# A change to a kernel

A Trainium2 kernel in raw Bass. Each change is traced through the code before it is run; then its result is given, and at the end why.

## The inputs

From the reference program:

~~~python
D_MODEL = 1024
BATCH = 1
SEQ = 512
DEPTH = 2
N_POOL_LAYERS = DEPTH // 2
N_ATTN_LAYERS = DEPTH - N_POOL_LAYERS
POOL_WINDOWS = (2, 4, 8, 16)
N_POOL_GROUPS = len(POOL_WINDOWS)
POOL_GROUP_DIM = D_MODEL // N_POOL_GROUPS
BRANCHES = ((128, 1), (512, 4), (2048, 16))
N_BRANCHES = len(BRANCHES)
HEAD_DIM = 64
N_HEADS = D_MODEL // HEAD_DIM
D_ATTN = N_HEADS * HEAD_DIM
ATTN_BLOCK = 128
D_FF = 2816
CONV_WIDTH = 3
EPS = 1e-6
ADA_SCALE = 0.5
CHUNK = 64
HEAD_DIM_2 = 128
MIX_WIDTH = D_MODEL
RET_WIDTH = MIX_WIDTH // 2
SB_WIDTH = MIX_WIDTH - RET_WIDTH
N_RET_HEADS = RET_WIDTH // HEAD_DIM_2
N_SB_HEADS = SB_WIDTH // HEAD_DIM_2
D_FF_2 = ((8 * D_MODEL // 3 + 255) // 256) * 256
SB_BLOCK = 128
ROPE_BASE = 10000.0
IN_WIDTHS = (RET_WIDTH, RET_WIDTH, RET_WIDTH, RET_WIDTH, SB_WIDTH, SB_WIDTH, SB_WIDTH)
IN_WIDTH = sum(IN_WIDTHS)
IN_SPLITS = tuple(int(c) for c in np.cumsum(IN_WIDTHS)[:-1])
_drawn_inputs = setup_inputs
def setup_inputs(seed=0):
    out = dict(first_inputs(seed))
    for name, value in second_inputs(seed + 1).items():
        if name != "x":
            out[name + "_2"] = value
    return out
def setup_inputs(seed=0):
    import zlib
    import numpy as np
    out = dict(_drawn_inputs(seed))
    spreads = {}
    factors = {'kv_norm_g': 4.282,
     'kv_ada_b': 5.988,
     'ffn_conv_b': 6.619,
     'ret_norm_g_2': 5.876,
     'sb_norm_g_2': 3.352,
     'norm2_g_2': 3.292,
     'final_g_2': 2.865}
    for name, (base, spread) in spreads.items():
        noise = np.random.default_rng([zlib.crc32(name.encode()), seed]).standard_normal(out[name].shape)
        drawn = base * np.exp(spread * noise) if base else spread * noise
        out[name] = __import__('jax').numpy.asarray(drawn.astype(out[name].dtype))
    for name, factor in factors.items():
        out[name] = (out[name] * factor).astype(out[name].dtype)
    return out
~~~

## The kernel

This version passes the check below. Parts that the changes do not touch are left out, as marked.

~~~python
import math
import numpy as np
import concourse.bass as bass
from concourse import mybir
F32 = mybir.dt.float32
F32R = mybir.dt.float32r
ALU = mybir.AluOpType
ACT = mybir.ActivationFunctionType
AX_X = mybir.AxisListType.X
D, S, F, KC, FC, HC = 1024, 512, 2816, 8, 22, 11
NEG = -1.0e30
EPS = 1e-6
# ... lines 13 to 18 left out
def plan():
# ... lines 20 to 42 left out
    shift, scale = ada("ada_w", 0, 0, list(range(8))), ada("ada_w", 0, 8, list(range(8, 16)))
# ... lines 44 to 52 left out
    first = ffn(("ffn_w_up", 0), ("ffn_w_up", FC), "ffn_w_down", 0)
# ... lines 54 to 127 left out
POOL0, FFN0, ATT0, WO0, FFN1, IN0, OUT0, FFN2, IN1, OUT1, FFN3 = (0, 17, 77, 149, 157, 217, 245, 253, 313, 341, 349)
# ... lines 129 to 132 left out
RES = {"pool": 0, FFN0: 11, WO0: 30, FFN1: 41, OUT0: 57, FFN2: 65, OUT1: 81, FFN3: 89}
# ... lines 134 to 151 left out
def mm_at(t):
    if t in POOL_IN:
        return 5 + POOL_IN.index(t)
    return t + 1 if t < 4 else 15 if t in POOL_GRP else t + 7
def banks():
    every, n, of = (0, 1, 2, 3, 4, 5, 6), 0, {}
    def take(key, among=every):
        nonlocal n
        n += 1
        of[key] = among[n % len(among)]
# ... lines 162 to 169 left out
        for key, n in zip(keys, among):
# ... lines 171 to 176 left out
    for t in range(FFN0 + 3, ATT0 - 3):
        take(t)
    place(halves(ATT0 - 3, 2, "norm2") + list(range(ATT0, ATT0 + 3)), (5, 6, 0, 1, 5, 6, 7, 2, 3, 4))
    for t in range(ATT0 + 3, WO0):
        take(t, (0, 1))
    for t in range(WO0, WO0 + 3):
        take(t, (0, 1, 4))
    for t in range(WO0 + 3, FFN1 - 3):
        take(t, (2, 3, 5, 6, 7))
    place(halves(FFN1 - 3, 3, "norm3") + list(range(FFN1, FFN1 + 3)), (0, 1, 2, 3, 4, 5, 7, 6, 0, 1))
    for t in range(FFN1 + 3, IN0):
        take(t)
# ... lines 189 to 197 stand in the diff
    return of
def blocks(m):
    return (1 if m == 0 else 2), (1 if m < 2 else 2)
# ... lines 201 to 207 left out
def turn_banks():
    order = []
# ... lines 210 to 222 left out
BANK = banks()
# ... lines 224 to 227 left out
        self.engine, self.met = engine, {}
    def wait_ge(self, sem, value):
        if value > self.met.get(id(sem), 0):
            self.engine.wait_ge(sem, value)
            self.met[id(sem)] = value
class Core:
    def __init__(self, nc, stream, cd, colsd, xt, basd, attd, retd, out):
# ... lines 235 to 241 left out
        self.H1H, self.H1L = at("H1H", 18432, 4096, F32R), at("H1L", 35072, 4096, F32R)
# ... lines 243 to 248 left out
        self.PS = [nc.alloc_psum_tensor(f"PS{i}", [128, 512], F32) for i in range(8)]
# ... lines 250 to 287 left out
        self.HH, self.HL = at("H2Hc", 115456, 4096, F32R), at("H2Lc", 132096, 4096, F32R)
        self.RT = at("RT", 148480, 3072)
        self.Q = [at(f"Q{i}", 160768 + 2048 * i, 512) for i in range(3)]
        self.K = [at(f"K{i}", 166912 + 2048 * i, 512) for i in range(3)]
        self.G = [at(f"G{i}", 173056 + 2048 * i, 512) for i in range(2)]
        self.W = [at("WS", 177152, 2048), at("WR", 219136, 2048)]
        self.CT, self.MU = at("CT", 227328, 4), at("MU", 227392, 16)
        self.TMP = {"k": at("TMP0", 185344, 512), "q": at("TMP1", 187392, 512)}
        self.AA, self.SPL = at("AA", 189440, 1280), at("SPL", 194560, 1280)
        self.SPH, self.SPO = at("SPH", 199680, 1280, F32R), at("SPO", 204800, 1280, F32R)
        self.KR = at("KR", 209920, 256, F32R)
        self.OB = [at(f"OB{i}", 210944 + 2048 * i, 512) for i in range(2)]
        self.OC = [at(f"OC{i}", 215040 + 2048 * i, 512) for i in range(2)]
        self.ONES = self.ONE128[:, :]
        self.IDENT, self.STRICT, self.MEANS = self.BAS[:, 0:128], self.BAS[:, 384:512], self.BAS[:, 512:576]
        self.ONE, self.EPSC = self.KON[:, 0:1], self.KON[:, 1:2]
# ... lines 304 to 313 left out
        self.hi, self.lod, self.mm = sem("hi"), sem("lod"), sem("mm")
# ... lines 315 to 318 left out
        self.res, self.xh, self.xl = sem("res"), sem("xh"), sem("xl")
# ... lines 320 to 325 left out
        self.qk, self.vf, self.vt, self.vv, self.s1, self.b4, self.ex, self.nd = (
            sem(n) for n in ("qk", "vf", "vt", "vv", "s1", "b4", "ex", "nd"))
# ... lines 328 to 330 left out
        self.kr, self.turn, self.tmp1, self.tmp2, self.rot, self.sinp, self.rq = (
            sem(n) for n in ("kr", "turn", "tmp1", "tmp2", "rot", "sinp", "rq"))
        self.sexp, self.mx, self.sqk, self.g0 = (sem(n) for n in ("sexp", "mx", "sqk", "g0"))
        self.vw, self.turned, self.ct, self.ws, self.wr = (sem(n) for n in ("vw", "turned", "ct", "ws", "wr"))
        self.zr, self.rd, self.ro, self.oo_r, self.rsq, self.gs = (
            sem(n) for n in ("zr", "rd", "ro", "oo_r", "rsq", "gs"))
        self.zs, self.abs, self.lnp, self.spl, self.zf, self.msk, self.sph, self.spo = (
            sem(n) for n in ("zs", "abs", "lnp", "spl", "zf", "msk", "sph", "spo"))
        self.lat, self.laf, self.wex, self.wst, self.so, self.oo_s, self.ssq = (
            sem(n) for n in ("lat", "laf", "wex", "wst", "so", "oo_s", "ssq"))
        self.fmm, self.fln, self.frs, self.fy, self.fg, self.fh, self.fl = (
            sem(n) for n in ("fmm", "fln", "frs", "fy", "fg", "fh", "fl"))
# ... lines 343 to 347 left out
    def mod(self, first, n=8):
# ... lines 349 to 368 left out
def chunk(buf, k):
    return buf[:, 512 * k:512 * k + 512]
# ... lines 371 to 376 left out
def residue(ap, r, n):
    return ap[:, 0:128 * n].rearrange("p (m r j) -> p m r j", r=4, j=32)[:, :, r, :]
def apart(ap, m, g):
# ... lines 380 to 388 stand in the diff
    return buf[:, :].rearrange("p (h y d) -> p y h d", h=4, y=4)[:, y]
def pe_program(c):
    nc, q = c.nc, Queue(c.nc.tensor)
    PS = c.PS
    free = {}
    def vacate(b):
        if b in free:
            q.wait_ge(*free[b])
    def mm(out, weights, moving, start, stop):
        return nc.tensor.matmul(out, weights, moving, start=start, stop=stop, skip_group_check=True)
# ... lines 399 to 403 left out
    def gemm(t, H, L, ready, freed, mid=None, order=None):
        b, n = BANK[t], UNITS[TILES[t][0]][2][TILES[t][1]][3]
        order = order or tuple(range(n))
# ... lines 407 to 415 left out
        free[b] = freed
# ... lines 417 to 425 left out
        free[b] = freed
    def group(t0, inputs, freed, order=tuple(range(8)), split=4, hook=None):
        for n, k in enumerate(order[:split]):
            for x in range(3):
                H, L, ready = inputs[x]
                if n == 0:
                    q.wait_ge(*c.low(t0 + x))
                    vacate(BANK[t0 + x])
                q.wait_ge(*ready(k))
                three(PS[BANK[t0 + x]][:, :], t0 + x, 128 * k, chunk(H, k), chunk(L, k), n == 0, False)
                if hook:
                    hook(3 * n + x)
        for x in range(3):
            H, L, ready = inputs[x]
            for k in order[split:]:
                q.wait_ge(*ready(k))
                ins = three(PS[BANK[t0 + x]][:, :], t0 + x, 128 * k, chunk(H, k), chunk(L, k), False, k == order[-1])
            ins.then_inc(c.mm, 1)
            free[BANK[t0 + x]] = freed[x]
# ... lines 445 to 448 left out
    def norm(v, b):
# ... lines 450 to 454 left out
        mm(PS[b][:, :], c.ONES, c.squared(v, 7)[:, :], False, True).then_inc(c.nmm, 1)
        free[b] = (c.nln, NORMN[v] + 1)
    def half_norm(v, b, part):
# ... lines 458 to 461 left out
        mm(PS[b][:, 0:256], c.ONES, part_of(c.squared(v, 7), 0, part), False, True).then_inc(c.nmm, 1)
        free[b] = (c.nln, NORMN[v] + 1 + part)
    def halves(t, H, L, v, bank, first, order=None):
        n = UNITS[TILES[t][0]][2][TILES[t][1]][3]
        order = order or tuple(range(n))
# ... lines 467 to 479 left out
    def entry(t0, H, L, ready, v, bank, freed):
        def some(x, part, k):
# ... lines 482 to 507 left out
    def split(first):
# ... lines 509 to 517 left out
        ins = mm(PS[b][:, :], c.ONES, chunk(c.PM, k), k == 0, k == 7)
    ins.then_inc(c.nmm, 1)
    free[b] = (c.nln, 1)
# ... lines 521 to 536 left out
        free[x] = (c.pu, x + 1)
# ... lines 538 to 552 left out
    for n in range(5):
        gemm(9 + n, c.H1H, c.H1L, lambda k: (c.gol, late_first.index(k) + 1), (c.res, RES["pool"] + n + 1),
             order=late_first)
# ... lines 556 to 591 left out
        free[b] = (c.vv, 3 * p + x + 1)
    def scores(p, m):
        i, u = p % 2, 4 * p + m
        QT, KT = c.QT[i], c.KT[i]
        n, w = blocks(m)
        q.wait_ge(c.qk, 6 * p + 6)
        for hh in range(2):
            po, b = slice(64 * hh, 64 * hh + 64), 2 + hh
            vacate(b)
            mm(PS[b][:, 0:128 * n], QT[po, 128 * m:128 * m + 128], KT[po, 128 * (m + 1 - n):128 * m + 128], True, True)
        for g in (1, 2):
            for r in range(4):
                for hh in range(2):
                    po, o = slice(64 * hh, 64 * hh + 64), 512 * g + 128 * m + 32 * r
                    out = apart(PS[2 + hh][32 * r:32 * r + 32, :], m, g)
                    keys = residue(KT[po, 512 * g:512 * g + 512], r, 2 * w)
                    ins = mm(out, QT[po, o:o + 32], keys, False, True)
                    if g == 2 and r == 3:
                        ins.then_inc(c.s1, 1)
                        free[2 + hh] = (c.b4, 2 * u + hh + 1)
    def turn_p(p, m):
        u = 4 * p + m
        n, w = blocks(m)
        tiles = [c.SB[u % 2][:, 512 * hh + 128 * x:512 * hh + 128 * x + 128] for x in range(n, n + w) for hh in range(2)]
        tiles += [c.SB[u % 2][:, 512 * hh + 128 * x:512 * hh + 128 * x + 128] for hh in range(2) for x in range(n)]
        q.wait_ge(c.nd, 2 * u + 2)
        for x in range(sets(m)):
            b = TURN["p", u, x]
            vacate(b)
            turn4(b, tiles[4 * x:4 * x + 4], c.tr)
            free[b] = (c.ptd, turned(u + 1)[1]) if x else (c.pta, u + 1)
    def values(p, i):
        u, VV = 4 * p + 2 * i, c.VV[p % 2]
        both = c.PT[:, :].rearrange("p (i n) -> p i n", i=2)
        w = blocks(2 * i)[1]
        q.wait_ge(c.pta, u + 2)
        q.wait_ge(c.ptd, turned(u + 2)[1])
        q.wait_ge(c.vv, 3 * p + 1 + w)
        vacate(5)
        for j in range(2):
            m = 2 * i + j
            n = blocks(m)[0]
            for x in range(n):
                for hh in range(2):
                    o, t = 128 * (m + 1 - n + x) + 64 * hh, 1024 * j + direct(m, hh, x)
                    mm(PS[5][64 * hh:64 * hh + 64, 128 * j:128 * j + 128], VV[:, o:o + 64], c.PT[:, t:t + 128],
                       j == x == 0, False)
        for x in range(w):
            for r in range(4):
                for hh in range(2):
                    o, t = 512 * (x + 1) + 128 * r + 64 * hh, dilated(hh, x) + 32 * r
                    out = PS[5][64 * hh:64 * hh + 64, 0:256].rearrange("p (i n) -> p i n", i=2)
                    ins = mm(out[:, :, 32 * r:32 * r + 32], VV[:, o:o + 64], both[:, :, t:t + 32], False, x == w - 1)
        ins.then_inc(c.pv, 1)
        free[5] = (c.ot, 2 * p + i + 1)
    for t in range(72):
        p, x = divmod(t, 9)
        if p and x in (0, 2, 4, 7):
            turn_p(p - 1, {0: 0, 2: 1, 4: 2, 7: 3}[x])
        elif p and x in (3, 8):
            values(p - 1, x // 8)
        def mid(k):
            if k == 2:
# ... lines 655 to 657 left out
                    turn_v(p, 0)
                if x == 7:
# ... lines 660 to 665 stand in the diff
        if PAIR_TILES[x][2] == "q":
            gemm(ATT0 + t, c.H1H, c.H1L, hq, freed, mid)
        else:
            gemm(ATT0 + t, c.AH, c.AL, hkv, freed, mid)
# ... lines 670 to 702 stand in the diff
        h = 4 * l + x
        vacate(5)
        q.wait_ge(c.wr, 4 * l + 4)
        for y in range(4):
            q.wait_ge(c.rd, 4 * h + y + 1)
            o = 512 * x + 128 * y
            ins = mm(PS[5][:, 128 * y:512], c.W[1][:, o:o + 128], c.AA[:, OFF[y]:OFF[y] + WID[y]],
                     y == 0, y == 3)
        ins.then_inc(c.ro, 1)
        free[5] = (c.oo_r, h + 1)
# ... lines 713 to 752 stand in the diff
        turn4(7, [c.SG[:, 128 * y:128 * y + 128] for y in range(4)], c.turned)
        free[7] = (c.ct, l + 1)
    def value_tiles(l, t0, kind):
        for j in range(4):
# ... lines 757 to 760 left out
            elif kind == 0 and j == 3:
                factor(l)
            for y, b in enumerate(VBK[kind]):
                if j == 0:
                    vacate(b)
                for i in range(2):
                    k = 2 * j + i
                    q.wait_ge(*split(16 * l)(k))
# ... lines 769 to 778 left out
    def both():
        norm(4, 7)
        q.wait_ge(c.ssum2, 7)
        vacate(6)
        mm(PS[6][:, :], c.ONES, c.SG[:, :], True, True).then_inc(c.nmm2, 1)
        free[6] = (c.t0, 1)
    for l, first, out, f, ffn0 in ((0, IN0, OUT0, 2, FFN2), (1, IN1, OUT1, 3, FFN3)):
        value_tiles(l, first, 0)
        value_tiles(l, first + 4, 1)
        for t in range(20):
            x, ph = divmod(t, 5)
            if x and ph == 1:
# ... lines 791 to 808 stand in the diff
            gemm(first + 8 + t, c.H1H, c.H1L, split(16 * l), freed, mid)
        s3(l, 3)
# ... lines 811 to 813 left out
        def hook(n):
            if n == 3:
                finish(l, 3, 0)
                r2(l, 3)
# ... lines 818 to 824 stand in the diff
    half_norm(8, BANK["last"], 1)
def act_program(c):
    nc, q = c.nc, Queue(c.nc.scalar)
    PS = c.PS
# ... lines 829 to 831 left out
    def act(out, src, fn=ACT.Copy, **kw):
        return nc.scalar.activation(out, src, fn, **kw)
    def prep(t):
        nonlocal made
        while made <= min(t, NTILE - 1):
            u, j = TILES[made]
            o, n = sum(words(x) for x in UNITS[u][2][:j]), words(UNITS[u][2][j])
            q.wait_ge(c.raw[PLACE[u] % 2], 16 * (PLACE[u] // 2 + 1))
            q.wait_ge(c.mm, mm_at(made - 3) if made >= SPLIT + 3 else mm_at(3))
            act(c.WH[made % 3][:, 0:n], c.RAW[PLACE[u] % 2][:, o:o + n]).then_inc(c.hi, 1)
            made += 1
    def square(v, k, second=False):
        if second:
# ... lines 845 to 847 left out
            act(out[:, :], c.xk(k), ACT.Square, scale=c.cols("final_g", k)).then_inc(c.sq2, 1)
# ... lines 849 to 857 left out
        act(c.squared(v, k)[:, :], c.xk(k), ACT.Square, scale=1.0).then_inc(c.sq, 1)
    def half_square(v, k, part, first):
        q.wait_ge(c.res, first + nth(v, k, part))
        q.wait_ge(c.nmm, NORMN[v])
        q.wait_ge(c.ssum, SUMN[v] + (added(v, k - 2, part) if k - 2 >= 8 - HALVED[v] else k - 2))
        act(part_of(c.squared(v, k), 0, part), part_of(c.XT, k, part), ACT.Square, scale=1.0).then_inc(c.sq, 1)
    def root(v, b, out):
        q.wait_ge(c.nmm, NORMN[v] + 1)
        q.wait_ge(c.kon, 1)
        act(out[:, :], PS[b][:, :], ACT.Ln, bias=c.EPSC, scale=1.0 / D).then_inc(c.nln, 1)
        q.wait_ge(c.nln, NORMN[v] + 1)
        act(out[:, :], out[:, :], ACT.Exp, scale=-0.5).then_inc(c.nrs, 1)
    def half_root(v, b, out, part):
        q.wait_ge(c.nmm, NORMN[v] + 1 + part)
        out = part_of(out, 0, part)
        act(out, PS[b][:, 0:256], ACT.Ln, bias=c.EPSC, scale=1.0 / D).then_inc(c.nln, 1)
        q.wait_ge(c.nln, NORMN[v] + 1 + part)
        act(out, out, ACT.Exp, scale=-0.5).then_inc(c.nrs, 1)
# ... lines 876 to 879 left out
    def high(a, v, gains, shift):
        def make(part, k):
# ... lines 882 to 884 left out
            act(part_of(c.H1H, k, part), c.NORM[v]["T"][e % 3][:, 0:256], ACT.Identity,
                scale=c.AB[:, gains + k:gains + k + 1], bias=c.mod(shift + k, 1)).then_inc(c.nh, 1)
# ... lines 887 to 909 left out
    def split_x(k, gains, freed):
        q.wait_ge(c.mm, freed)
        act(chunk(c.H1H, k), c.xk(k), scale=gains[:, k:k + 1]).then_inc(c.xh, 1)
# ... lines 913 to 917 left out
    for k in range(8):
        q.wait_ge(c.d_x[k // 2], 16)
        act(chunk(c.PM, k), c.xk(k), ACT.Square).then_inc(c.sq, 1)
# ... lines 921 to 925 left out
    for i, n in enumerate(POOLED):
        b = n - 3 if i < 5 else BANK[POOL_IN[n]]
        q.wait_ge(c.mm, 4 if i < 5 else mm_at(POOL_IN[n]))
# ... lines 929 to 933 left out
    for e, g in enumerate(GROUPS):
        for d in range(2):
            n = 2 * g + d
            q.wait_ge(c.mm, mm_at(POOL_IN[2]) + 2 * e + d + 1)
            act(chunk(c.H1H, n), PS[BANK["grp", d, g]][:, :], scale=c.cols("pool_scale", n)).then_inc(c.goh, 1)
# ... lines 939 to 942 left out
    def ffn(f, t0, v=None, late=None, gains=None):
# ... lines 944 to 947 left out
        for half in range(2):
            for jj in range(HC):
# ... lines 950 to 956 left out
                if f < 2:
                    q.wait_ge(c.mm, mm_at(ta))
                    q.wait_ge(c.gl, n - 2 if jj > 1 else 0)
                    act(c.Y[f][i][:, :], PS[BANK[ta]][:, :], ACT.Identity,
                        scale=c.cols("ffn_conv_w", f * 66 + 44 + j), bias=c.cols("ffn_conv_b", f * 22 + j)
# ... lines 962 to 969 left out
                if half and jj == 0:
                    q.wait_ge(c.mm, mm_at(t0 + 29))
                act(chunk(c.GH[f], jj), SI[:, :]).then_inc(c.gh, 1)
            if half:
                table("natural_log_exp")
            for n in range({0: 5, 3: 6}.get(f, 8) if half else 8):
# ... lines 976 to 978 left out
                q.wait_ge(c.res, RES[t0] + 8 + n + 1)
# ... lines 980 to 982 left out
                if f == 3:
                    act(c.xk(n), c.xk(n), scale=c.cols("final_g_2", n)).then_inc(c.gained, 1)
# ... lines 985 to 989 left out
    def for_kv(part, k):
        q.wait_ge(c.gain, 7)
        q.wait_ge(c.at, 8 * part + k + 1)
        act(part_of(c.AH, k, part), part_of(c.AT, k, part), ACT.Identity, scale=c.AB[:, 24 + k:25 + k],
            bias=c.mod(96 + k, 1)).then_inc(c.ah1, 1)
# ... lines 995 to 1003 left out
    def v_copy(p, x):
        q.wait_ge(c.vt, 3 * p + x + 1)
        q.wait_ge(c.pv, 2 * p - 2)
        act(chunk(c.VV[p % 2], x), PS[TURN["v", p, x]][:, :]).then_inc(c.vv, 1)
    def exps(p, m):
        u, w = 4 * p + m, 128 * sum(blocks(m))
        for hh in range(2):
            z = 8 * (u % 2) + 4 * hh
            sb = c.SB[u % 2][:, 512 * hh:512 * hh + w]
            q.wait_ge(c.mx, 2 * u + hh + 1)
            act(sb, sb, ACT.Exp, bias=c.STAT[:, z + 1:z + 2], scale=1.0, accum_out=c.STAT[:, z + 2:z + 3]
                ).then_inc(c.ex, 1)
    def p_copy(p, m):
        u = 4 * p + m
        q.wait_ge(c.tr, turned(u)[0] + 1)
        q.wait_ge(c.pv, u // 2)
        o = 1024 * (u % 2)
        act(c.PT[:, o:o + 512], PS[TURN["p", u, 0]][:, :]).then_inc(c.pta, 1)
# ... lines 1022 to 1028 left out
    def out_high(k):
        q.wait_ge(c.ot, 2 * k + 2)
        q.wait_ge(c.mm, mm_at(ATT0 + 68))
        act(chunk(c.H1H, k), chunk(c.OT, k)).then_inc(c.oh, 1)
    for t in range(72):
# ... lines 1034 to 1036 left out
        elif p and x in (3, 8):
# ... lines 1038 to 1045 left out
        elif p and x in (0, 2, 5):
            exps(p - 1, {0: 1, 2: 2, 5: 3}[x])
        g, what = PAIR_TILES[x][1:]
        q.wait_ge(c.mm, mm_at(ATT0 + t))
        if what == "v":
            q.wait_ge(c.vt, 3 * p if g else 3 * p - 2)
            q.wait_ge(c.al0, 8)
            P = PS[BANK[ATT0 + t]][:, :]
# ... lines 1054 to 1056 left out
            else:
                act(blocked(c.VF[:, :]), ordered(P)).then_inc(c.vf, 1)
        else:
# ... lines 1060 to 1075 stand in the diff
    exps(7, 3)
    p_copy(7, 3)
    o_copy(7, 1)
    out_high(7)
    for n in range(3):
        prep(WO0 + 3 + n)
    for n in range(5):
        prep(WO0 + n + 2)
        q.wait_ge(c.res, RES[WO0] + n + 1)
        square(3, n)
    edge(3, BANK["norm3"], RES[WO0], FFN1, c.NORM[3]["R"], high(2, 3, 32, 72))
# ... lines 1087 to 1108 stand in the diff
            a = c.AA[:, OFF[y]:OFF[y] + WID[y]]
            q.wait_ge(c.laf, 4 * h + 4 - y)
            act(a, a, ACT.Exp).then_inc(c.wex, 1)
# ... lines 1112 to 1118 stand in the diff
        q.wait_ge(c.ro, h + 1)
        q.wait_ge(c.fl, 2 * h)
        act(c.OB[1][:, :], PS[5][:, :]).then_inc(c.oo_r, 1)
        q.wait_ge(c.oo_r, h + 1)
        act(c.OC[1][:, :], c.OB[1][:, :], ACT.Square).then_inc(c.rsq, 1)
    def gate(h):
        table("silu")
        g = c.G[h % 2]
        q.wait_ge(c.g0, h + 1)
        act(g[:, :], g[:, :], ACT.Silu).then_inc(c.gs, 1)
# ... lines 1129 to 1141 stand in the diff
        q.wait_ge(c.ct, l + 1)
        for y in range(4):
            q.wait_ge(c.vw, 6 * l + min(y, 2) + 1)
            q.wait_ge(c.mm, mm_at(first + 3) if y == 3 else 0)
            act(values_of(c.W[0], y), by_head(PS[VBK[0][y]][:, :]), scale=c.CT[:, y:y + 1]).then_inc(c.ws, 1)
    def both():
# ... lines 1148 to 1150 left out
        act(T, T, ACT.Ln, bias=c.EPSC, scale=1.0 / D).then_inc(c.sstep, 1)
        q.wait_ge(c.sstep, 1)
        act(T, T, ACT.Exp, scale=-0.5).then_inc(c.t2, 1)
    for l, first, out, f, ffn0 in ((0, IN0, OUT0, 2, FFN2), (1, IN1, OUT1, 3, FFN3)):
        prep(first + 2)
        q.wait_ge(c.mm, mm_at(first - 1))
        act(c.KR[:, :], c.BAS[:, 128:384]).then_inc(c.kr, 1)
        for t in range(8):
            prep(first + t + 2)
            if t == 1:
                if l == 0:
                    both()
                else:
                    q.wait_ge(c.gl, 66)
                    q.wait_ge(c.sp, 22)
# ... lines 1166 to 1204 stand in the diff
            prep(out + n + 2)
            q.wait_ge(c.res, RES[out] + n + 1)
            square(5 + 2 * l, n)
            split_x(n, c.cols("norm2_g_2", 8 * l, 8), mm_at(out - 1))
# ... lines 1209 to 1214 left out
    last = RES[FFN3] + 8
    for part in range(2):
# ... lines 1217 to 1222 left out
        for k in (6, 7):
            x = part_of(c.XT, k, part)
            q.wait_ge(c.sq, SQN[8] + nth(8, k, part))
            act(x, x, scale=c.cols("final_g_2", k)).then_inc(c.gained, 1)
def dve_program(c):
    nc, q = c.nc, Queue(c.nc.vector)
    PS = c.PS
# ... lines 1230 to 1240 left out
    def modulation():
        nonlocal adas
        first = UNITS[ada[adas]][1]
# ... lines 1244 to 1247 left out
        for n in range(2):
            src = AR[:, 1024 * n:1024 * n + 1024]
            bias = c.cols("ada_b", first + n) if first < 96 else c.cols("kv_ada_b", first - 96 + n)
# ... lines 1251 to 1254 left out
    def prep(t):
        nonlocal made
        while made <= min(t, NTILE - 1):
            u, j = TILES[made]
            while made >= FFN0 and adas < len(ada) and ada[adas] < u:
                modulation()
            o, n, i = sum(words(x) for x in UNITS[u][2][:j]), words(UNITS[u][2][j]), made % 3
            q.wait_ge(c.hi, made + 1 - SPLIT)
            q.wait_ge(c.mm, mm_at(made - 3) if made >= SPLIT + 3 else mm_at(3))
            tt(c.WL[i][:, 0:n], c.RAW[PLACE[u] % 2][:, o:o + n], c.WH[i][:, 0:n].bitcast(F32), ALU.subtract
               ).then_inc(c.lod, 1)
            made += 1
    def gains(n, first, name, i, scale, count=8):
# ... lines 1268 to 1314 left out
        S = part_of(c.SS, 0, part)
# ... lines 1316 to 1355 left out
    def residual(first, n, t, gate=None):
# ... lines 1357 to 1412 left out
    def ffn(f, t0, v=None, gate=None, gains=None):
# ... lines 1414 to 1417 left out
        for half in range(2):
            for jj in range(HC):
# ... lines 1420 to 1430 left out
                else:
                    q.wait_ge(c.mm, mm_at(ta))
                    q.wait_ge(c.nrs, NORMN[6 if f == 2 else 8])
                    tt(SI[:, :], PS[BANK[ta]][:, :], c.SG[:, :], ALU.mult).then_inc(c.sa, 1)
                prep(ta + 3)
                q.wait_ge(c.mm, mm_at(ta + 1))
# ... lines 1437 to 1440 left out
                tt(SI[:, :], SI[:, :], PS[BANK[ta + 1]][:, :], ALU.mult).then_inc(c.gm, 1)
                q.wait_ge(c.gh, n)
                tt(chunk(c.GL[f], jj), SI[:, :], chunk(c.GH[f], jj).bitcast(F32), ALU.subtract).then_inc(c.gl, 1)
# ... lines 1444 to 1462 left out
    def kv_root(e):
        part, k = divmod(e, 8)
        q.wait_ge(c.nrs, NORMN[2] + 1 + part)
        q.wait_ge(c.res, RES[FFN0] + 8 + nth(2, 7, part))
# ... lines 1467 to 1480 left out
    for k in range(8):
        q.wait_ge(c.av0, k + 1)
        tt(chunk(c.H1L, k), c.AV0[k % 6][:, :], chunk(c.H1H, k).bitcast(F32), ALU.subtract).then_inc(c.al0, 1)
        if k in (1, 4):
            prep(ATT0 + 3 + k // 3)
    def scores(p, m):
        u = 4 * p + m
        n, w = blocks(m)
        q.wait_ge(c.al0, 8)
        q.wait_ge(c.tr, turned(u - 1)[0] if u else 0)
        q.wait_ge(c.d_att, 16)
        for hh in range(2):
            sb = c.SB[u % 2][:, 512 * hh:512 * hh + 512]
            q.wait_ge(c.s1, 2 * u + hh + 1)
            stt(sb[:, 0:128 * n], c.ATT[:, 256 - 128 * n:256], float(SL[0][2 * p + hh]), PS[2 + hh][:, 0:128 * n],
                ALU.mult, ALU.add)
            for g in (1, 2):
                o = 96 + 160 * g + 96 - 32 * m
                ins = stt(apart(sb, m, g), c.ATT[:, o:o + 64 * w].rearrange("p (m j) -> p m j", j=32),
                          float(SL[g][2 * p + hh]), apart(PS[2 + hh], m, g), ALU.mult, ALU.add)
            ins.then_inc(c.b4, 1)
        for hh in range(2):
            o, z = 512 * hh, 8 * (u % 2) + 4 * hh
            q.wait_ge(c.b4, 2 * u + hh + 1)
            step(nc.vector.tensor_reduce(c.STAT[:, z:z + 1], c.SB[u % 2][:, o:o + 128 * (n + w)], AX_X, ALU.max))
            nc.vector.tensor_scalar(c.STAT[:, z + 1:z + 2], c.STAT[:, z:z + 1], -1.0, None, ALU.mult
                                    ).then_inc(c.mx, 1)
    def weights(p, m):
        u, w = 4 * p + m, 128 * sum(blocks(m))
        for hh in range(2):
            z = 8 * (u % 2) + 4 * hh
            sb = c.SB[u % 2][:, 512 * hh:512 * hh + w]
            q.wait_ge(c.ex, 2 * u + hh + 1)
            step(nc.vector.reciprocal(c.STAT[:, z + 3:z + 4], c.STAT[:, z + 2:z + 3]))
            nc.vector.tensor_scalar(sb, sb, c.STAT[:, z + 3:z + 4], None, ALU.mult).then_inc(c.nd, 1)
    def p_copy(p, m):
        u = 4 * p + m
        if sets(m) == 1:
            return
        n = 128 * (2 * sum(blocks(m)) - 4)
        q.wait_ge(c.tr, turned(u)[0] + 2)
        q.wait_ge(c.pv, u // 2)
        o = 1024 * (u % 2) + 512
        nc.vector.tensor_copy(c.PT[:, o:o + n], PS[TURN["p", u, 1]][:, 0:n]).then_inc(c.ptd, 1)
    def out_low(k):
        q.wait_ge(c.oh, k + 1)
        tt(chunk(c.H1L, k), chunk(c.OT, k), chunk(c.H1H, k).bitcast(F32), ALU.subtract).then_inc(c.old, 1)
    for t in range(72):
        p, x = divmod(t, 9)
        if p and x in (0, 2, 4, 7):
            p_copy(p - 1, {0: 0, 2: 1, 4: 2, 7: 3}[x])
        prep(ATT0 + t + 2)
        if x == 7:
            scores(p, 0)
        elif p and x in (0, 2, 5):
            scores(p - 1, {0: 1, 2: 2, 5: 3}[x])
        elif x == 8:
# ... lines 1538 to 1552 stand in the diff
    for n in range(3):
        prep(WO0 + 3 + n)
    for n in range(5):
        prep(WO0 + n + 2)
        residual(RES[WO0], n, WO0 + n, 64)
        add_square(3, n)
    edge(3, RES[WO0], 64, FFN1, over_root(2, 3, RES[WO0]), shifted(2, 3, 32, 72), low_half(2, 3))
# ... lines 1560 to 1563 left out
    def both():
# ... lines 1565 to 1567 left out
        tt(T, c.SS[:, :], PS[6][:, :], ALU.mult).then_inc(c.t0, 1)
        q.wait_ge(c.t0, 1)
# ... lines 1570 to 1597 stand in the diff
            q.wait_ge(c.wex, 4 * h + 4 - y)
            tt(a, a, c.STRICT, ALU.mult).then_inc(c.wst, 1)
        later(3)
        for y in (2, 1, 0):
            later(y)
# ... lines 1603 to 1609 stand in the diff
            b, c0 = SBK[y]
            tt(c.AA[:, OFF[y]:OFF[y] + WID[y]], PS[b][:, c0:c0 + WID[y]],
               c.RT[:, 512 * (h % 4):512 * (h % 4) + WID[y]], ALU.mult).then_inc(c.rd, 1)
    def values_out(l, first):
        q.wait_ge(c.ct, l + 1)
        for y in range(4):
            P, mu, ct = by_head(PS[VBK[1][y]][:, :]), c.MU[:, 4 * y:4 * y + 4], c.CT[:, y:y + 1]
            q.wait_ge(c.vw, 6 * l + 3 + min(y, 2) + 1)
            q.wait_ge(c.mm, mm_at(first + 7) if y == 3 else 0)
            step(nc.vector.tensor_reduce(mu, P, AX_X, ALU.add))
            step(nc.vector.tensor_scalar(mu, mu, ct, 1.0 / 128, ALU.mult, ALU.mult))
# ... lines 1621 to 1628 stand in the diff
        if r:
# ... lines 1630 to 1635 stand in the diff
        for t in range(28):
            x, ph = divmod(t - 8, 5)
            h = 4 * l + x
            if t >= 8 and ph == 3:
# ... lines 1640 to 1644 left out
            if t < 8:
                if t == 1 and l == 0:
                    both()
                elif t == 5:
# ... lines 1649 to 1653 left out
                elif t == 7:
                    values_out(l, first)
                continue
# ... lines 1657 to 1666 stand in the diff
            n = 2 * x + ph // 2
            q.wait_ge(c.mm, mm_at(first + t))
            if n >= 3 and ph < 4:
                q.wait_ge(c.so if n % 2 else c.ro, 4 * l + (n - 3) // 2 + 1)
            if ph in (0, 1):
                stt((c.Q if ph else c.K)[n % 3][:, :], P, 128.0 ** -0.5 if ph else 1.0, c.SG[:, :], ALU.mult, ALU.mult
                    ).then_inc(c.sqk, 1)
            elif ph in (2, 3):
# ... lines 1675 to 1687 stand in the diff
            prep(out + n + 2)
            residual(RES[out], n, out + n)
# ... lines 1690 to 1693 left out
    def left(k, part):
        half_residual(RES[FFN3] + 8, k, NTILE - 8 + k, part, None, 8)
# ... lines 1696 to 1700 left out
    for part in range(2):
# ... lines 1702 to 1704 left out
        q.wait_ge(c.res, RES[FFN3] + 8 + nth(8, 7, part))
# ... lines 1706 to 1709 left out
def pool_program(c):
# ... lines 1711 to 1715 left out
    nc.gpsimd.memset(c.EPSC, EPS).then_inc(c.kon, 1)
    for k in (0, 2, 4, 6):
        q.wait_ge(c.oh, k + 1)
        tt(chunk(c.H1L, k), chunk(c.OT, k), chunk(c.H1H, k).bitcast(F32), ALU.subtract).then_inc(c.olp, 1)
    for l in range(2):
        for x in range(4):
            h = 4 * l + x
            for n, (what, bufs) in enumerate((("k", c.K), ("q", c.Q))):
                dst, tp = bufs[(2 * x + 1) % 3][:, :], c.TMP[what][:, :]
                q.wait_ge(c.tmp2, 2 * h + n + 1)
                q.wait_ge(c.turn, l + 1)
                tt(tp, tp, c.SIN, ALU.mult).then_inc(c.sinp, 1)
                q.wait_ge(c.rot, 2 * h + n + 1)
                q.wait_ge(c.sinp, 2 * h + n + 1)
                tt(dst, dst, tp, ALU.add).then_inc(c.rq, 1)
# ... lines 1731 to 1734 left out
def sp_program(c):
    nc, q = c.nc, Queue(c.nc.sync)
    def load(u):
# ... lines 1738 to 1740 left out
        elif UNITS[u][0] == "main":
            dst, sem = c.RAW[n % 2], c.raw[n % 2]
            if n >= 2:
                for t, (v, _) in enumerate(TILES):
                    if UNITS[v][0] == "main" and PLACE[v] == n - 2:
                        q.wait_ge(*(c.low(t) if t >= SPLIT else (c.mm, mm_at(t))))
# ... lines 1747 to 1761 left out
    after = {TILES[t][0]: t for t in (ATT0 + 5, IN0 + 5, IN1 + 5)}
    for u in range(6, len(UNITS)):
# ... lines 1764 to 1767 left out
        elif u in after:
            q.wait_ge(c.mm, mm_at((IN0 if after[u] == IN0 + 5 else IN1) - 1))
# ... lines 1770 to 1805 left out
    ins = {k: np.asarray(v) for k, v in inputs.items()}
# ... lines 1807 to 1815 left out
~~~

## The check

Each version is built for the chip and then run in the instruction-level simulator with its race detector on. The run must end, and the outputs must be finite and agree with the reference within bounds. A version can fail by a data race, a semaphore race, a deadlock, NaN or inf, wrong values, a read of memory that it has not written, or a refusal by the build. The simulator fills memory that was never written with NaN and refuses most reads of bytes that still belong to an earlier tile.

## Change 1, to the kernel above

~~~diff
--- before.py
+++ after.py
@@ -189,9 +189,9 @@
     for first, out, ffn, end in ((IN0, OUT0, FFN2, IN1), (IN1, OUT1, FFN3, NTILE)):
         place(range(first + 8, out), (0, 1) * 10)
         for t in range(out, out + 3):
-            take(t, (0, 1, 3))
+            take(t, (0, 1, 6))
         for t in range(out + 3, ffn):
-            take(t, (2, 4, 5, 6, 7))
+            take(t, (2, 3, 4, 5, 7))
         for t in range(ffn, min(end, NTILE - 2)):
             take(t)
     place(halves(NTILE - 2, 8, "last"), (0, 1, 2, 3, 7))
@@ -380,9 +380,9 @@
     n, w = blocks(m)
     return ap[:, 128 * n:128 * (n + w)].rearrange("p (m g j) -> p m g j", g=2, j=32)[:, :, g - 1, :]
 OFF, WID = (0, 512, 896, 1152), (512, 384, 256, 128)
-SBK = ((2, 0), (3, 0), (4, 0), (3, 384))
-LBK = ((5, 0), (6, 0), (7, 0), (6, 384))
-VBK = ((2, 3, 4, 5), (0, 1, 6, 7))
+SBK = ((2, 0), (3, 0), (4, 0), (4, 256))
+LBK = ((5, 0), (6, 0), (7, 0), (7, 256))
+VBK = ((3, 4, 5, 2), (0, 1, 6, 7))
 def by_head(ap):
     return ap.rearrange("p (h d) -> p h d", h=4)
 def values_of(buf, y):
@@ -660,6 +660,8 @@
                     scores(p, 0)
                 elif p and x in (0, 2, 5):
                     scores(p - 1, {0: 1, 2: 2, 5: 3}[x])
+                elif t == 71:
+                    scores(7, 1)
         if t < 3:
             continue
         freed = (c.vf, t + 1 - qk_at(t)) if PAIR_TILES[x][2] == "v" else (c.qk, qk_at(t))
@@ -670,33 +672,31 @@
     turn_p(7, 0)
     turn_v(7, 1)
     turn_v(7, 2)
-    scores(7, 1)
+    scores(7, 2)
     def tail(n):
-        if n == 9:
-            values(7, 0)
-        elif n in (7, 15, 20):
-            turn_p(7, {7: 1, 15: 2, 20: 3}[n])
-            if n == 20:
-                values(7, 1)
-        elif n in (8, 16):
-            scores(7, {8: 2, 16: 3}[n])
+        if n in (1, 8, 13):
+            turn_p(7, {1: 1, 8: 2, 13: 3}[n])
+        elif n == 2:
+            scores(7, 3)
+        elif n in (5, 16):
+            values(7, n // 16)
     def ho(k):
         return (c.old if k % 2 else c.olp, k // 2 + 1)
-    group(WO0, [(c.H1H, c.H1L, ho)] * 3, [(c.res, RES[WO0] + n + 1) for n in range(3)], split=7, hook=tail)
+    group(WO0, [(c.H1H, c.H1L, ho)] * 3, [(c.res, RES[WO0] + n + 1) for n in range(3)], split=6, hook=tail)
     for n in range(3, 5):
         gemm(WO0 + n, c.H1H, c.H1L, ho, (c.res, RES[WO0] + n + 1))
     halves(WO0 + 5, c.H1H, c.H1L, 3, BANK["norm3"], RES[WO0])
     ffn(1, FFN1, None, (3, BANK["norm3"]))
-    def products(l, x, K, Q, done):
-        for y in range(4):
+    def products(K, Q, order, done):
+        for y in order:
             b, c0 = SBK[y]
             vacate(b)
-            ins = mm(PS[b][:, c0:c0 + WID[y]], K[:, 128 * y:128 * y + 128], Q[:, 128 * y:512], c0 == 0, True)
-        ins.then_inc(done, 1)
+            mm(PS[b][:, c0:c0 + WID[y]], K[:, 128 * y:128 * y + 128], Q[:, 128 * y:512],
+               y < 2 or y == (3 if order[0] else 2), True).then_inc(done, 1)
     def r1(l, x):
         h, n = 4 * l + x, (2 * x + 1) % 3
         q.wait_ge(c.rq, 2 * h + 2)
-        products(l, x, c.K[n], c.Q[n], c.zr)
+        products(c.K[n], c.Q[n], (0, 1, 2, 3), c.zr)
         for y in (0, 1, 2, 3):
             free[SBK[y][0]] = (c.rd, 4 * h + y + 1)
     def r2(l, x):
@@ -713,40 +713,39 @@
     def s1(l, x):
         h, n = 4 * l + x, 2 * x % 3
         q.wait_ge(c.sqk, 2 * h + 2)
-        products(l, x, c.K[n], c.Q[n], c.zs)
-        for y in (0, 1, 2, 3):
-            free[SBK[y][0]] = (c.zf, 4 * h + y + 1)
+        products(c.K[n], c.Q[n], (3, 2, 1, 0), c.zs)
+        for y in (3, 2, 1, 0):
+            free[SBK[y][0]] = (c.zf, 4 * h + 4 - y)
     def s2(l, x):
         h = 4 * l + x
         q.wait_ge(c.kr, l + 1)
         for y in (3, 2, 1, 0):
             b, c0 = LBK[y]
             vacate(b)
-            for j in range(y, 4):
-                q.wait_ge(c.spo, 4 * h + j + 1)
+            for j in range(3, y - 1, -1):
+                q.wait_ge(c.spo, 4 * h + 4 - j)
                 out, key = PS[b][:, c0 + 128 * (j - y):c0 + WID[y]], c.UNEGR if j == y else c.NONESR
-                mm(out, key, c.SPH[:, OFF[j]:OFF[j] + WID[j]], j == y and y != 1, j == 3)
-                ins = mm(out, key, c.SPO[:, OFF[j]:OFF[j] + WID[j]], False, j == 3)
+                mm(out, key, c.SPH[:, OFF[j]:OFF[j] + WID[j]], j == 3 and y != 2, j == y)
+                ins = mm(out, key, c.SPO[:, OFF[j]:OFF[j] + WID[j]], False, j == y)
             ins.then_inc(c.lat, 1)
         for y in (3, 2, 1, 0):
             free[LBK[y][0]] = (c.laf, 4 * h + 4 - y)
     def s3(l, x):
         h = 4 * l + x
-        vacate(2)
+        vacate(5)
         q.wait_ge(c.ws, 4 * l + 4)
         for y in (3, 2, 1, 0):
             q.wait_ge(c.wst, 4 * h + 4 - y)
             o = 512 * x + 128 * y
-            ins = mm(PS[2][:, 128 * y:512], c.W[0][:, o:o + 128], c.AA[:, OFF[y]:OFF[y] + WID[y]], y == 3, y == 0)
+            ins = mm(PS[5][:, 128 * y:512], c.W[0][:, o:o + 128], c.AA[:, OFF[y]:OFF[y] + WID[y]], y == 3, y == 0)
         ins.then_inc(c.so, 1)
-        free[2] = (c.oo_s, h + 1)
+        free[5] = (c.oo_s, h + 1)
     def finish(l, x, r):
         n = 8 * l + 2 * x + r
-        b = 6 if r else 7
         q.wait_ge(c.rsq if r else c.ssq, 4 * l + x + 1)
-        vacate(b)
-        mm(PS[b][:, :], c.ONES, c.OC[r][:, :], True, True).then_inc(c.fmm, 1)
-        free[b] = (c.fln, n + 1)
+        vacate(7)
+        mm(PS[7][:, :], c.ONES, c.OC[r][:, :], True, True).then_inc(c.fmm, 1)
+        free[7] = (c.fln, n + 1)
     def factor(l):
         q.wait_ge(c.nrs if l else c.fac, NORMN[7] if l else 1)
         vacate(7)
@@ -791,18 +790,16 @@
                 r1(l, x - 1)
             elif x and ph == 2:
                 r2(l, x - 1)
-            elif x and ph == 3:
-                finish(l, x - 1, 1)
             def mid(k):
-                if k != 4:
-                    return
-                if x and ph == 0:
+                if x and ph == 0 and k == 4:
                     s3(l, x - 1)
-                elif x and ph == 1:
+                elif x and ph == 1 and k == 4:
                     finish(l, x - 1, 0)
-                elif ph == 2:
+                elif ph == 2 and k == 4:
+                    if x:
+                        finish(l, x - 1, 1)
                     s1(l, x)
-                elif ph == 4:
+                elif ph == 4 and k == 2:
                     s2(l, x)
             h = 4 * l + x
             freed = ((c.sqk, 2 * h + 1), (c.sqk, 2 * h + 2), (c.rot, 2 * h + 1), (c.rot, 2 * h + 2), (c.g0, h + 1))[ph]
@@ -818,7 +815,7 @@
             elif n == 8:
                 finish(l, 3, 1)
         group(out, [(c.HH, c.HL, mixed)] * 3, [(c.res, RES[out] + n + 1) for n in range(3)],
-              (4, 0, 5, 1, 6, 2, 7, 3), 7, hook)
+              (4, 0, 5, 1, 6, 2, 7, 3), 6, hook)
         for n in range(3, 8):
             gemm(out + n, c.HH, c.HL, mixed, (c.res, RES[out] + n + 1))
         ffn(f, ffn0, split(16 * l + 8), None, lambda k: norm(5 + 2 * l, 7) if k == 2 else None)
@@ -1060,16 +1057,17 @@
             q.wait_ge(c.pv, 2 * p - 2)
             act(blocked(chunk((c.QT if what == "q" else c.KT)[p % 2], g)), ordered(PS[BANK[ATT0 + t]][:, :]),
                 scale=0.125 if what == "q" else 1.0).then_inc(c.qk, 1)
-        if t >= 69:
+        if t in (69, 70):
             out_high(2 * (t - 69))
             out_high(2 * (t - 69) + 1)
+    prep(WO0 + 2)
     p_copy(7, 0)
+    exps(7, 1)
     v_copy(7, 1)
     v_copy(7, 2)
-    out_high(6)
-    prep(WO0 + 2)
-    exps(7, 1)
     p_copy(7, 1)
+    for k in (4, 5, 6):
+        out_high(k)
     exps(7, 2)
     o_copy(7, 0)
     p_copy(7, 2)
@@ -1087,22 +1085,23 @@
     table("silu")
     q.wait_ge(c.gain, 9)
     ffn(1, FFN1, 4, gains=c.AB[:, 0:8])
-    def s1_ahead(h):
-        q.wait_ge(c.zs, h + 1)
+    def s1(h, some):
         q.wait_ge(c.ro, h)
-        for y in range(4):
-            b, c0 = SBK[y]
-            act(c.AA[:, OFF[y]:OFF[y] + WID[y]], PS[b][:, c0:c0 + WID[y]], ACT.Abs).then_inc(c.abs, 1)
-        for y in range(4):
+        for y in some:
+            (b, c0), n = SBK[y], 4 * h + 4 - y
             a = c.AA[:, OFF[y]:OFF[y] + WID[y]]
-            q.wait_ge(c.abs, 4 * h + y + 1)
+            q.wait_ge(c.zs, max(n, 4 * h + 2))
+            act(a, PS[b][:, c0:c0 + WID[y]], ACT.Abs).then_inc(c.abs, 1)
+        for y in some:
+            n, a = 4 * h + 4 - y, c.AA[:, OFF[y]:OFF[y] + WID[y]]
+            q.wait_ge(c.abs, n)
             act(a, a, ACT.Exp, scale=-1.0).then_inc(c.sexp, 1)
-            q.wait_ge(c.sexp, 4 * h + y + 1)
+            q.wait_ge(c.sexp, n)
             act(a, a, ACT.Ln, bias=c.ONE).then_inc(c.lnp, 1)
-    def s1(h):
+    def s1_high(h):
         q.wait_ge(c.lat, 4 * h)
-        for y in range(4):
-            q.wait_ge(c.msk, 4 * h + y + 1)
+        for y in (3, 2, 1, 0):
+            q.wait_ge(c.msk, 4 * h + 4 - y)
             act(c.SPH[:, OFF[y]:OFF[y] + WID[y]], c.SPL[:, OFF[y]:OFF[y] + WID[y]]).then_inc(c.sph, 1)
     def s2(h):
         for y in (3, 2, 1, 0):
@@ -1112,7 +1111,7 @@
     def s3(h):
         q.wait_ge(c.so, h + 1)
         q.wait_ge(c.fl, 2 * h - 1)
-        act(c.OB[0][:, :], PS[2][:, :]).then_inc(c.oo_s, 1)
+        act(c.OB[0][:, :], PS[5][:, :]).then_inc(c.oo_s, 1)
         q.wait_ge(c.oo_s, h + 1)
         act(c.OC[0][:, :], c.OB[0][:, :], ACT.Square).then_inc(c.ssq, 1)
     def r2(h):
@@ -1129,13 +1128,14 @@
         table("natural_log_exp")
     def finish(h, r):
         n = 2 * h + r
-        OB, OC = c.OB[r], c.OC[r]
+        OC = c.OC[r]
         q.wait_ge(c.fmm, n + 1)
-        act(OC[:, :], PS[6 if r else 7][:, :], ACT.Ln, bias=c.EPSC, scale=1.0 / 128).then_inc(c.fln, 1)
+        act(OC[:, :], PS[7][:, :], ACT.Ln, bias=c.EPSC, scale=1.0 / 128).then_inc(c.fln, 1)
         q.wait_ge(c.fln, n + 1)
         act(OC[:, :], OC[:, :], ACT.Exp, scale=-0.5).then_inc(c.frs, 1)
-        q.wait_ge(c.fg if r else c.fy, h + 1 if r else n + 1)
-        act(chunk(c.HH, h % 4 if r else 4 + h % 4), OB[:, :]).then_inc(c.fh, 1)
+    def head_high(h, r):
+        q.wait_ge(c.fg if r else c.fy, h + 1 if r else 2 * h + 1)
+        act(chunk(c.HH, h % 4 if r else 4 + h % 4), c.OB[r][:, :]).then_inc(c.fh, 1)
     def values_out(l, first):
         q.wait_ge(c.turned, l + 1)
         act(c.CT[:, :], PS[7][:, :].rearrange("p (y t) -> p y t", y=4)[:, :, 0]).then_inc(c.ct, 1)
@@ -1166,39 +1166,47 @@
                     root(6, 7, c.SG)
             elif t == 3:
                 values_out(l, first)
+        def turned_pair(t, h, ph):
+            tp, b = c.TMP["k" if ph == 2 else "q"], BANK[first + 8 + t]
+            q.wait_ge(c.mm, mm_at(first + 8 + t))
+            q.wait_ge(c.rq, 2 * h - 3 + ph)
+            act(tp[0:64, :], PS[b][64:128, :]).then_inc(c.tmp1, 1)
+            act(tp[64:128, :], PS[b][0:64, :]).then_inc(c.tmp2, 1)
         for t in range(20):
             x, ph = divmod(t, 5)
             h = 4 * l + x
             if ph == 1 and x:
                 gate(h - 1)
             elif ph == 3:
-                s1(h)
+                s1_high(h)
             prep(first + 8 + t + 2)
             if ph == 0 and x:
                 s3(h - 1)
             elif ph == 1 and x:
                 finish(h - 1, 0)
+                head_high(h - 1, 0)
             elif ph == 2:
                 if x:
                     r2(h - 1)
-                s1_ahead(h)
-            elif ph == 3 and x:
-                finish(h - 1, 1)
+                    finish(h - 1, 1)
+                s1(h, (3, 2))
+                if x:
+                    head_high(h - 1, 1)
+                turned_pair(t, h, 2)
+                s1(h, (1, 0))
+            elif ph == 3:
+                turned_pair(t, h, 3)
             elif ph == 4:
                 s2(h)
-            if ph in (2, 3):
-                tp, b = c.TMP["k" if ph == 2 else "q"], BANK[first + 8 + t]
-                q.wait_ge(c.mm, mm_at(first + 8 + t))
-                q.wait_ge(c.rq, 2 * h - 3 + ph)
-                act(tp[0:64, :], PS[b][64:128, :]).then_inc(c.tmp1, 1)
-                act(tp[64:128, :], PS[b][0:64, :]).then_inc(c.tmp2, 1)
         prep(out + 2)
         h = 4 * l + 3
         s3(h)
         gate(h)
         finish(h, 0)
+        head_high(h, 0)
         r2(h)
         finish(h, 1)
+        head_high(h, 1)
         for n in range(3):
             prep(out + 3 + n)
         for n in range(8):
@@ -1538,15 +1546,18 @@
             weights(p, 0)
         elif p and x in (1, 3, 6):
             weights(p - 1, {1: 1, 3: 2, 6: 3}[x])
-        if t >= 69:
+        if t in (69, 70):
             out_low(2 * (t - 69) + 1)
+    scores(7, 1)
+    prep(WO0 + 2)
+    weights(7, 1)
     p_copy(7, 0)
-    prep(WO0 + 2)
-    scores(7, 1)
-    for r in (1, 2):
-        weights(7, r)
-        p_copy(7, r)
-        scores(7, r + 1)
+    scores(7, 2)
+    p_copy(7, 1)
+    out_low(5)
+    weights(7, 2)
+    scores(7, 3)
+    p_copy(7, 2)
     weights(7, 3)
     p_copy(7, 3)
     out_low(7)
@@ -1570,28 +1581,27 @@
         tt(T, T, c.SS[:, :], ALU.mult).then_inc(c.t1, 1)
         q.wait_ge(c.t2, 1)
         tt(c.SG[:, :], T, c.SS[:, :], ALU.mult).then_inc(c.fac, 1)
-    def s1(h):
-        q.wait_ge(c.abs, 4 * h + 4)
+    def s1(h, some):
         q.wait_ge(c.lat, 4 * h)
-        for y in range(4):
-            b, c0 = SBK[y]
+        for y in some:
+            (b, c0), n = SBK[y], 4 * h + 4 - y
             z, a, s = PS[b][:, c0:c0 + WID[y]], c.AA[:, OFF[y]:OFF[y] + WID[y]], c.SPL[:, OFF[y]:OFF[y] + WID[y]]
-            q.wait_ge(c.lnp, 4 * h + y + 1)
+            q.wait_ge(c.lnp, n)
             stt(s, z, 0.0, a, ALU.max, ALU.add).then_inc(c.spl, 1)
-            q.wait_ge(c.spl, 4 * h + y + 1)
+            q.wait_ge(c.spl, n)
             tt(a, z, s, ALU.subtract).then_inc(c.zf, 1)
-            q.wait_ge(c.zf, 4 * h + y + 1)
+            q.wait_ge(c.zf, n)
             tt(s[:, 0:128], s[:, 0:128], c.STRICT, ALU.mult).then_inc(c.msk, 1)
     def s1_low(h):
-        for y in range(4):
+        for y in (3, 2, 1, 0):
             o = slice(OFF[y], OFF[y] + WID[y])
-            q.wait_ge(c.sph, 4 * h + y + 1)
+            q.wait_ge(c.sph, 4 * h + 4 - y)
             tt(c.SPO[:, o], c.SPL[:, o], c.SPH[:, o].bitcast(F32), ALU.subtract).then_inc(c.spo, 1)
     def s2(h):
         def later(y):
             b, c0 = LBK[y]
             a = c.AA[:, OFF[y]:OFF[y] + WID[y]]
-            q.wait_ge(c.lat, 4 * h + (3 if y == 3 else 4 - y))
+            q.wait_ge(c.lat, 4 * h + max(2, 4 - y))
             tt(a, a, PS[b][:, c0:c0 + WID[y]], ALU.add).then_inc(c.laf, 1)
         def strict(y):
             a = c.AA[:, OFF[y]:OFF[y] + 128]
@@ -1603,7 +1613,7 @@
             strict(y + 1)
         strict(0)
     def r1(h):
-        q.wait_ge(c.zr, h + 1)
+        q.wait_ge(c.zr, 4 * h + 4)
         q.wait_ge(c.d_ret, 16 * (h // 4 + 1))
         q.wait_ge(c.so, h + 1)
         for y in range(4):
@@ -1621,8 +1631,7 @@
             stt(values_of(c.W[1], y), P, ct, mu.unsqueeze(2).broadcast_to([128, 4, 128]), ALU.mult, ALU.subtract
                 ).then_inc(c.wr, 1)
     def finish(h, r):
-        n = 2 * h + r
-        OB, out = c.OB[r][:, :], h % 4 if r else 4 + h % 4
+        n, OB = 2 * h + r, c.OB[r][:, :]
         q.wait_ge(c.frs, n + 1)
         stt(OB, OB, c.cols("ret_norm_g_2" if r else "sb_norm_g_2", h), c.OC[r][:, :], ALU.mult, ALU.mult
             ).then_inc(c.fy, 1)
@@ -1630,6 +1639,8 @@
             q.wait_ge(c.fy, n + 1)
             q.wait_ge(c.gs, h + 1)
             tt(OB, OB, c.G[h % 2][:, :], ALU.mult).then_inc(c.fg, 1)
+    def head_low(h, r):
+        n, OB, out = 2 * h + r, c.OB[r][:, :], h % 4 if r else 4 + h % 4
         q.wait_ge(c.fh, n + 1)
         tt(chunk(c.HL, out), OB, chunk(c.HH, out).bitcast(F32), ALU.subtract).then_inc(c.fl, 1)
     for l, first, out, f, ffn0 in ((0, IN0, OUT0, 2, FFN2), (1, IN1, OUT1, 3, FFN3)):
@@ -1657,10 +1668,13 @@
             if ph == 1 and x:
                 r1(h - 1)
                 finish(h - 1, 0)
+                head_low(h - 1, 0)
             elif ph == 2:
-                s1(h)
-            elif ph == 3 and x:
-                finish(h - 1, 1)
+                if x:
+                    finish(h - 1, 1)
+                s1(h, (3, 2))
+                if x:
+                    head_low(h - 1, 1)
             elif ph == 4:
                 s2(h)
             P = PS[BANK[first + t]][:, :]
@@ -1675,13 +1689,17 @@
                 q.wait_ge(c.tmp2, 2 * h + ph - 1)
                 q.wait_ge(c.turn, l + 1)
                 tt((c.K if ph == 2 else c.Q)[n % 3][:, :], P, c.COS, ALU.mult).then_inc(c.rot, 1)
+                if ph == 2:
+                    s1(h, (1, 0))
             else:
                 tt(c.G[h % 2][:, :], P, c.SG[:, :], ALU.mult).then_inc(c.g0, 1)
         prep(out + 2)
         h = 4 * l + 3
         r1(h)
         finish(h, 0)
+        head_low(h, 0)
         finish(h, 1)
+        head_low(h, 1)
         for n in range(3):
             prep(out + 3 + n)
         for n in range(8):
~~~

### Trace

1. The hunks in diff order:
   - `banks()`: `out..out+2` go to (0,1,6), the next five to (2,3,4,5,7).
   - `SBK` y=3 moves to bank 4 at column 256, `LBK` y=3 to bank 7 at column 256, and `VBK[0]` is permuted.
   - PE `mid`: `scores(7,1)` enters tile t=71.
   - PE tail: new hook positions, split 6.
   - `products`: order argument, start flag, one increment per y.
   - PE `s1`/`s2`/`s3`/`finish`: y order reversed, `s3` into bank 5, both `finish` into bank 7.
   - PE `mid`: `finish(…,1)` moves to ph 2, `s2` to k==2; the out group uses split 6.
   - ACT and DVE attention tails reordered.
   - ACT and DVE `s1` take `some`; `finish` is split into `finish` plus `head_high`/`head_low`; `turned_pair` moves.
   - DVE `r1` waits `zr` at 4h+4.

2. Start flags in `products`. Bank 4 holds y=2 at columns 0..255 and y=3 at 256..383, 384 of 512. For order (0,1,2,3) `order[0]` is 0, so y=2 starts and y=3 does not. For (3,2,1,0) y=3 starts and y=2 does not. Does the second write find stale bits? The PSUM page of the Trainium skill says a start clears the bits of the whole bank on the written quadrants, so the second product overwrites its disjoint columns.

3. `s2` on PE. y=3 opens bank 7 with start True at j=3. y=2 has no start: j=3 overwrites columns 128..255, its SPO product adds, then j=2 overwrites 0..127 and adds to 128..255. y=1 in bank 6 starts at j=3 on 256..383, then j=2 and j=1 widen leftwards over cleared bits. y=0 does the same in bank 5. The sums are complete.

4. DVE reading bank 7: `q.wait_ge(c.lat, 4 * h + max(2, 4 - y))`. For h=0, y=3 and y=2 wait 2, y=1 waits 3, y=0 waits 4. Both writers of bank 7 are done before either read. `free[7]` ends at laf 4h+2, its second reader.

5. ACT reading bank 4: `q.wait_ge(c.zs, max(n, 4 * h + 2))`. For h=5, y=3 has n=21 but waits 22, after both bank-4 products. y=1 waits 23 and y=0 waits 24, each in its own bank. `zr` reaches 4h+4 before DVE `r1` reads.

6. The removed wait `q.wait_ge(c.abs, 4 * h + 4)`: can DVE read bank 4 for y=3 while ACT still does Abs of y=2 there? ACT issues Abs 3, Abs 2, Exp 3, Ln 3, and DVE waits the `lnp` of Ln 3. The PSUM page states ScalarE's queue is strict FIFO. Ln 3 additionally waits the `sexp` of Exp 3, issued behind Abs 2. The pool likewise reads all of `tp` after `tmp2` alone, with `tmp1` from the preceding ACT instruction. Abs 2 has ended by then. For y=1 and y=0 the banks are 3 and 2, with no sharing.

7. Counters in y order 3,2,1,0: `abs`, `sexp`, `lnp`, `spl`, `zf`, `msk`, `sph`, `spo` all use n=4h+4-y. Split as (3,2) then (1,0), they increment 4h+1..4h+4 in that order on both engines. `free` after `s1` is bank 4 at 4h+2, bank 3 at 4h+3, bank 2 at 4h+4, each the last zf of that bank.

8. Bank 5 life for a head: `s2` y=0 (laf 4h+4), `s3` (oo_s h+1), `r2` (oo_r h+1), next `s2`. Each calls vacate, and ACT `s3` reads PS[5]. Bank 7: `s2`, `finish` 0 (fln 2h+1), `finish` 1 (fln 2h+2), next `s2`. ACT `finish` reads PS[7] for both r. Bank 2 has no remaining `s3` reader.

9. Deadlock in ph 2, x=1, h=1. PE: `r2(0)`, then at k==4 `finish` waits rsq 1, then the products. ACT: `r2(0)` gives rsq, `finish(0,1)` waits fmm 2, `s1(1,(3,2))` waits zs 6, `head_high(0,1)` waits fg 1, `turned_pair` waits the tile, `s1(1,(1,0))`. DVE: `finish(0,1)` gives fg after gs from ph 1, `s1(3,2)`, `head_low` waits fh 2, then rot waits tmp2, then `s1(1,0)`. Every wait points to something already issued ahead on the other queue. PE needs none of this to finish its tile. At ph 3 `s1_high` waits msk 8, which DVE reaches.

10. OB/OC reuse. `s3(h)` waits fl 2h-1, which is `head_low(h-1,0)`. `r2(h)` waits fl 2h, which is `head_low(h-1,1)`. fy, fh and fl still count n=2h+r in order; `head_high` r=0 waits fy 2h+1, matching n=2h.

11. AA: ACT `s1` waits ro h, so `r2` of the previous head has read it. DVE `r1` waits so h+1. SPL writes wait lat 4h, after the previous SPH/SPO products.

12. Out group: banks 0,1,6 stay clear of 2-4 (`r1`), 5 and 7. Hooks at 3 and 8 lie below 3*6=18. Bank 6 vacates on laf 4h+3. The order's last two chunks, 7 and 3, come from head 3 and are read only after the hooks.

13. Attention tail, p=7 (u=28..31). At t=71, `scores(7,1)` vacates banks 2 and 3 on b4 57 and 58, given by DVE `scores(7,0)` at t=70; the tile itself is in bank 0 or 1. qk 48 is what `scores(7,0)` already needed. `prep(WO0+2)` (151) waits tile 148, ATT0+71, which needs nothing later.

14. Group hooks reach 17. n=1 `turn_p(7,1)` waits nd 60, from `weights(7,1)`, placed before any need of that turn. n=2 `scores(7,3)` waits b4 61 and 62 from `scores(7,2)`. n=5 `values(7,0)` waits pta 30, DVE `p_copy(7,1)` and vv 23; ACT has issued `p_copy(7,1)` and both v copies. n=8 waits nd 62: DVE `out_low(5)` needs oh 6, and ACT issues that after `p_copy(7,1)`, whose turn was n=1. n=13 waits nd 64, behind `p_copy(7,2)` (turn n=8, pv 15 from n=5). n=16 `values(7,1)` waits pta 32 and vv 24. Chunk 7 comes after split 6, so `out_high(7)` needing ot 16 is satisfiable.

15. SB reuse: DVE `scores(7,3)` waits tr through `turn_p(7,1)`, so SB[1] is free. `out_low` increments `old` for k=1,3,5,7, matching `ho`. The tables inside `turn_banks` and the `value_tiles` releases are on left-out lines; the order of turns is unchanged and y indexing is kept.

16. No fault was found. The riskiest access is DVE's bank-4 read of y=3 next to ACT's Abs of y=2, closed by `q.wait_ge(c.lnp, n)` behind the FIFO of ACT. The next is the shared bank-7 accumulation, closed by `max(2, 4 - y)`. The forecast is a pass, with some doubt left for the unprinted bank tables.

Verdict before the run: it passes the check (chance of passing: 85 in 100).

### Result

The version passed the check. It also gave the right result on a Trainium2 chip.

## Why change 1 passed

A near version failed with a data race:

~~~text
PsumBankConflict: PSUM bank conflict (core 0): DVE READ(PS4) and the earlier Activation READ(PS4) both use PSUM bank 4, partitions 0-31, and nothing orders them: the earlier instruction is Activation instruction #768 and engine DVE is only synchronized with Activation instructions through #767.
Prior Instruction I-16300 : ACT Activation out=[dt.float32@AA_167_set+896:[[1280, 128], [1, 256]]] in=[dt.float32@PS4_set:[[512, 128], [1, 256]], 0, 1, 0] func=ActivationFunctionType.Abs  update:S[abs]++1
[cut]
~~~

From that version to this one:

~~~diff
--- before.py
+++ after.py
@@ -1093,4 +1093,6 @@
             q.wait_ge(c.zs, max(n, 4 * h + 2))
             act(a, PS[b][:, c0:c0 + WID[y]], ACT.Abs).then_inc(c.abs, 1)
+        for y in some:
+            n, a = 4 * h + 4 - y, c.AA[:, OFF[y]:OFF[y] + WID[y]]
             q.wait_ge(c.abs, n)
             act(a, a, ACT.Exp, scale=-1.0).then_inc(c.sexp, 1)
~~~

The easiest break was bank 4, which `SBK = ((2, 0), (3, 0), (4, 0), (4, 256))` gives to both y=2 and y=3, while the change removes DVE's `q.wait_ge(c.abs, 4 * h + 4)`. Of ACT's semaphores, DVE's `stt` on y=3 now waits only for `q.wait_ge(c.lnp, n)`.

What holds it is the two-loop form of ACT `s1`. For `some` = (3, 2) the queue runs Abs 3, Abs 2, Exp 3, Ln 3, so the `lnp` of Ln 3 also covers Abs 2. The PSUM page states that ScalarE's queue is strict FIFO.

The near version lacks the second `for y in some:`, so its queue is Abs 3, Exp 3, Ln 3, Abs 2. Its message fits: the prior Activation writes `AA_167_set+896` with 256 columns, which is OFF[2] and WID[2], hence Abs of y=2, instruction #768. DVE is synchronized only through #767, which the near order makes Ln 3. The DVE read is therefore likely the `stt` on y=3; the message does not print it.

The deciding rule, from the PSUM page and enforced by the message: two engines may not touch one bank and quadrant at once, two reads included. This version ran right on the chip; no chip run of the near version is shown.

The trace in hindsight. The forecast was right, and step 6 decided it: it named the DVE read of y=3 beside Abs of y=2 and closed it by the queue order, which the near run confirms.

One false sentence, in step 9: "PE needs none of this to finish its tile". The ph 2 tile's own `mid` at k == 4 calls `finish(l, x - 1, 1)`, which for h=1 waits `rsq` 1, and ACT's `r2(0)` supplies that. No deadlock follows, since `ro` 1 is issued by PE before the tile.

The other recounted numbers hold. Step 15 rested on left-out lines for the turn banks and the `value_tiles` releases; the result settles those doubts for this check.

To carry over. When two tiles come to share a PSUM bank and a wait on all first reads is dropped, check that the remaining semaphore is raised behind every other engine's access to that bank, reads included; merging per-tile loops can move one past it.
